# A change to a kernel

A Trainium2 kernel in raw Bass. Each change is traced through the code before it is run; then its result is given, and at the end why.

## The inputs

From the reference program:

~~~python
D_MODEL = 2048
BATCH = 1
SEQ = 256
DEPTH = 1
GRID_W = 64
CTX_LEN = 256
N_MIXERS = 3
N_MOD = 6
EPS = 1e-6
NEG_INF = -1e30
D_FF = 5632
FFN_CONV = 3
CHUNK = 128
A_WIDTH = 2 * D_MODEL
A_GROUPS = 16
NA_HEADS = 16
NA_HEAD_DIM = D_MODEL // NA_HEADS
NA_KH_MAX = 8
NA_KW = 16
RNN_WIDTH = D_MODEL
RNN_HEADS = 16
RNN_HEAD_DIM = RNN_WIDTH // RNN_HEADS
RNN_CONV = 4
RG_C = 8.0
N_A_LAYERS = (DEPTH + N_MIXERS - 1) // N_MIXERS
N_B_LAYERS = (DEPTH + N_MIXERS - 2) // N_MIXERS
N_C_LAYERS = (DEPTH + N_MIXERS - 3) // N_MIXERS
DEPTH_2 = 2
CHUNK_2 = 64
N_META = 16
ROPE_THETA = 500000.0
NORM_EPS = 1e-5
N_A_LAYERS_2 = DEPTH_2 // 2
N_B_LAYERS_2 = DEPTH_2 - N_A_LAYERS_2
A_HEADS = 8
A_HEAD_DIM = D_MODEL // (2 * A_HEADS)
A_ROT = A_HEAD_DIM // 4
A_QBLOCK = 128
B_HEAD_DIM = 64
B_Q_HEADS = D_MODEL // B_HEAD_DIM
B_KV_HEADS = 4
B_GROUP = B_Q_HEADS // B_KV_HEADS
B_ROT = B_HEAD_DIM // 4
WINDOW = 128
WINDOW_CHUNKS = WINDOW // CHUNK_2
_drawn_inputs = setup_inputs
def setup_inputs(seed=0):
    out = dict(first_inputs(seed))
    for name, value in second_inputs(seed + 1).items():
        if name != "x":
            out[name + "_2"] = value
    return out
def setup_inputs(seed=0):
    import zlib
    import numpy as np
    out = dict(_drawn_inputs(seed))
    spreads = {}
    factors = {'ffn_conv_b': 3.44,
     'a_norm_2': 3.418,
     'a_lambda_q2_2': 3.05,
     'a_subln_2': 6.989,
     'kv_norm_2': 8.0,
     'b_norm_2': 8.0,
     'b_sinks_2': 8.0,
     'final_norm_2': 2.751}
    for name, (base, spread) in spreads.items():
        noise = np.random.default_rng([zlib.crc32(name.encode()), seed]).standard_normal(out[name].shape)
        drawn = base * np.exp(spread * noise) if base else spread * noise
        out[name] = jnp.asarray(drawn.astype(out[name].dtype))
    for name, factor in factors.items():
        out[name] = (out[name] * factor).astype(out[name].dtype)
    return out
~~~

## The kernel

This version passes the check below. Parts that the changes do not touch are left out, as marked.

~~~python
from contextlib import ExitStack
import concourse.bass as bass
from concourse import mybir
F32 = mybir.dt.float32
F32R = mybir.dt.float32r
ALU = mybir.AluOpType
ACT = mybir.ActivationFunctionType
AX = mybir.AxisListType
P = 128
D = 2048
T = 256
NM = 16
L = T + NM
KT = D // P
EPS1, EPS2 = 1e-6, 1e-5
GW = 2 * D
FF = 5632
NF = FF // 512
FPARTS = ((0, 4), (4, 4), (8, 3))
AH = 128
BH = 64
NEG = -1e30
BLK = ((0, 128), (128, 16), (144, 128))
XB = (0, 2)
ITEM_KEYS = ((0, 144), (P, 16), (0, L))
ITEM_BLOCKS = ((0, 1), (1,), (0, 1, 2))
G_IN = 8
G_OUT = G_IN + 16
G_FFN = []
_g = G_OUT + 8
for _f0, _nf in FPARTS:
    G_FFN.append((_g, _g + 2 * _nf))
    _g += 3 * _nf
G_A = _g
G_GATE = G_A + 12
G_AOUT = G_GATE + 4
G_KV = G_AOUT + 4
G_B = G_KV + 1
G_BG = G_B + 4
G_BOUT = G_BG + 4
ITEMS = 24
ITEM_AT = (3, 7, 10, 14, 17, 21)
ROPE_AT = (9, 13, 16, 20)
QUAD_AT = tuple(12 + 3 * n for n in range(16))
Q_TURN_AT = (10, 20, 26, 35)
O_TURN_AT = (44, 50, 59, 66)
TURN_BANK = (2, 3, 4)
def quads(t, step):
    return [n for n, a in enumerate(QUAD_AT) if a + step == t]
def due(t, step, items=True, before=True):
    out = []
    for i, a in enumerate(ITEM_AT):
        if items and a + step == t:
            out.append((i, 1))
        if before and a + step == t + 24:
            out.append((i, 2))
    return out
KB = 1024
BASE = 16512
O_RAW, O_HI, O_LO = BASE, BASE + 32 * KB, BASE + 48 * KB
O_XT = BASE + 64 * KB
O_V = BASE + 98 * KB
O_W = BASE + 130 * KB
O_ACC = BASE + 164 * KB
O_H = BASE + 180 * KB
O_ADA = BASE + 196 * KB
O_S = BASE + 204 * KB
def at(G, t):
    return G + t // 8, t % 8
TILES0 = {"n1": 0, "n2": 16, "a": 32, "b": 48}
RS_AT = {"n1": 1, "v": 2, "n2": 3, "f": 4, "a": 5, "b": 6, "z": 7}
PART_AT = {"n2": 0, "f": 8, "b": 24, "z": 36}
DG_AT = {"n1": 1, "n2": 2, "a": 3, "b": 4}
def tiles_at(t, first):
    return range(6) if t == first else range(2 * t - 4, 2 * t - 2) if 4 < t < 10 else ()
class Own:
    def __init__(self, eng, sem, base=0):
        self.eng, self.sem, self.base, self.n = eng, sem, base, 0
    def __call__(self, ins):
        self.n += 1
        ins.then_inc(self.sem, 1)
        self.eng.wait_ge(self.sem, self.base + self.n)
def units_before(G):
    return 8 * G - 64
def program(nc, a, out):
    with ExitStack() as ctx:
        sems = {}
        def sem(name):
            if name not in sems:
                sems[name] = ctx.enter_context(nc.semaphore(name))
            return sems[name]
        def place(name, shape, off, dt=F32):
            return nc.alloc_sbuf_tensor_at(name, shape, dt, offset=off)
# ... lines 94 to 96 left out
        wlo = place("wlo", [P, 4, 2, 512], O_LO, F32R)
        xth = place("xth", [P, KT, T], O_XT, F32R)
        xtl = place("xtl", [P, KT, T], O_XT + 17408, F32R)
        xmh = place("xmh", [P, KT, L], O_XT, F32R)
        xml = place("xml", [P, KT, L], O_XT + 17408, F32R)
# ... lines 102 to 185 left out
        ps = ctx.enter_context(nc.psum_tensor("ps", [P, 8, 512], F32))
        C_C, C_G0, C_G1, C_AN, C_KVN, C_BN = (slice(16 * i, 16 * i + 16) for i in range(6))
        C_BS, C_SUB = 96, 112
        ld = [sem(f"slab{i}_loaded") for i in range(4)]
        ada_used = sem("ada01_used")
        hi_ready, lo_ready, unit_used = sem("hi_ready"), sem("lo_ready"), sem("unit_used")
# ... lines 192 to 202 left out
        def _(sp):
            def slab(G, q, w, k, col):
                if isinstance(G, int) and G == G_IN:
                    sp.wait_ge(ada_used, 4 * (G - 1) + q + 1)
                else:
                    sp.wait_ge(lo_ready, units_before(G) - 8 + 2 * q + 2)
                dst = raw[:, q].rearrange("p u k n -> p (u k) n")
                sp.dma_start(dst, tiles(w)[k][:, :, bass.ds(col, 512)]).then_inc(ld[q], 16)
            def chunk(G, w, k0, col):
                for q in range(4):
                    slab(G, q, w, k0 + q, col)
            sp.dma_start(crows[:, :], a["c"][0].rearrange("(r q) -> r q", q=P)).then_inc(sem("c_loaded"), 16)
            for j in range(2):
                for i0, loop in (((0, False), (1, True)) if j == 0 else ((0, True),)):
                    def four(i):
                        for q in range(4):
                            if loop:
                                sp.wait_ge(ada_used, 16 * j + 4 * i + q - 3)
                            src = ada_w[bass.ds(i * 512 + q * 128, 128), j * D:(j + 1) * D]
                            sp.dma_start(rawv[:, q], src).then_inc(ld[q], 16)
# ... lines 223 to 225 left out
                    else:
                        four(i0)
                        sp.dma_start(h[:, :, :], a["x"][0].rearrange("(b p) n -> p b n", p=P)).then_inc(sem("x_loaded"), 16)
            chunk(G_IN, w_in, 0, GW)
            with sp.Fori(1, 8) as c:
                chunk(G_IN + c, w_in, 0, c * 512 + GW)
            with sp.Fori(0, 8) as c:
                chunk(G_IN + 8 + c, w_in, 0, c * 512)
            with sp.Fori(0, 4) as n:
                for half in range(2):
# ... lines 236 to 273 left out
            def acc_start(j, slot, n):
                pool.memset(acc[:, slot], 0.0).then_inc(sem("acc_zeroed"), 1)
                pool.wait_ge(sem("acc_zeroed"), n + 1)
                if n:
                    pool.wait_ge(sem("acc_started"), 16 * n)
                pool.dma_start(acc[0:1, slot], ada_b[:, j * D:(j + 1) * D]).then_inc(sem("acc_started"), 16)
            def stream_ada(j, k0, start=0, end=KT):
                for first, loop in (((0, False), (1, True)) if k0 == 0 else ((start, True),)):
                    def two(k):
                        for half in range(2):
                            if loop:
                                pool.wait_ge(ada_step, 2 * k + 2 * k0 - 1 + half)
                            src = ada_w[bass.ds(k * P, P), j * D + half * 1024:j * D + half * 1024 + 1024]
                            pool.dma_start(ada[:, half], src).then_inc(al[half], 16)
# ... lines 288 to 292 left out
            def rsqrt(name, cin, cout, w, scale, eps, parts=P):
                x, y = st[0:parts, cin:cin + w], st[0:parts, cout:cout + w]
                pool.tensor_scalar(x, x, scale, eps, ALU.mult, ALU.add).then_inc(sem("rs1"), 1)
                pool.wait_ge(sem("rs1"), RS_AT[name] - (RS_AT[name] > RS_AT["a"]))
                pool.tensor_tensor(y, x, neghalf[0:parts, 0:w], ALU.pow).then_inc(sem("rs"), 1)
# ... lines 298 to 343 left out
        def _(act):
            def load(dst, src, name):
                act.dma_start(dst, src).then_inc(sem(name), 16)
            def cast(G, r, first=False):
                if r % 2 == 0:
                    act.wait_ge(ld[r // 2], G * 16 + 16)
                if not first:
                    act.wait_ge(unit_used, units_before(G) + (r - 3))
                act.activation(whi[:, r % 4], raw[:, r // 2, r % 2], ACT.Copy).then_inc(hi_ready, 1)
            def sums(name, srcs, cin):
                for b, src in enumerate(srcs):
                    w = src.shape[0]
                    if b:
                        act.wait_ge(sem("ss_" + name), b)
                    act.activation(junk[0:w, :], src, ACT.Square,
                                   accum_out=st[0:w, cin + b:cin + b + 1]).then_inc(sem("ss_" + name), 1)
            def part(name, n, srcs, i, col=64):
                nb = len(srcs)
                for b, src in enumerate(srcs):
                    w = src.shape[0]
                    if isinstance(i, int) and PART_AT[name] + i * nb + b == 0:
                        pass
                    else:
                        act.wait_ge(sem("part"), i * nb + (PART_AT[name] + b))
                    act.activation(ps[0:w, 7:8, :], src[:, bass.ds(n * 512, 512)].rearrange("p (o n) -> p o n", o=1),
                                   ACT.Square, accum_out=st[0:w, bass.ds(n * nb + (col + b), 1)])\
                       .then_inc(sem("part"), 1)
            def spread(name, t, dests, first=4):
                for k in tiles_at(t, first):
                    for e, (n, xh) in enumerate(dests):
                        i = k * len(dests) + e
                        act.wait_ge(sem("ntmp"), TILES0[name] + i + 1)
                        act.activation(xh[:, k, 0:n], ntmp[:, i % 2, 0:n], ACT.Copy).then_inc(sem("nh"), 1)
            act.wait_ge(sem("c_turned"), 1)
            act.activation(ccol[:, :], ps[:, 2, 0:KT], ACT.Silu).then_inc(sem("ccol_ready"), 1)
# ... lines 379 to 387 left out
            def v_out(c, par):
                act.wait_ge(unit_used, c * 8 + 8)
                for tok in range(2):
                    act.activation(v[:, bass.ds(c, 1), tok, :], ps[:, 2 * par + tok:2 * par + tok + 1, :],
                                   ACT.Gelu_apprx_tanh).then_inc(sem("v_ready"), 1)
                    act.wait_ge(sem("v_ready"), c * 2 + (tok + 1))
                    act.activation(utmp[:, None, :], v[:, bass.ds(c, 1), tok, :], ACT.Square,
                                   accum_out=st[:, bass.ds(c * 2 + (64 + tok), 1)]).then_inc(sem("ssv"), 1)
            def v_chunk(c, par, first=False):
                for r in range(8):
                    if isinstance(c, int):
                        spread("n1", c * 8 + r, [(T, xth)], 0)
                    if r == 3 and not first:
                        v_out(c - 1, 1 - par)
                    cast(G_IN + c, r, first and r < 4)
            def ws_load(c):
                load(wsr[:, :, :], a["a_w_s"][0].rearrange("g p q -> p g q")[:, bass.ds(c * 2, 2), :], "ws_loaded")
            def gv_load(c):
                load(gvb[:, :], a["a_g_v"][0:1, bass.ds(c * 512, 512)].broadcast_to([P, 512]), "gv_loaded")
# ... lines 407 to 413 left out
            def u_out(c, par):
                act.wait_ge(unit_used, c * 8 + 72)
                for tok in range(2):
                    act.activation(ut[:, tok], ps[:, 2 * par + tok, :], ACT.Gelu_apprx_tanh)\
                       .then_inc(sem("u_ready"), 1)
            def us_out(c):
                act.wait_ge(sem("us_turned"), c * 2 + 2)
                for tok in range(2):
                    act.activation(ush[:, bass.ds(c * 4, 4), tok * P:tok * P + P],
                                   ps[:, 6 + tok, :].rearrange("p (k q) -> p k q", q=P), ACT.Copy)\
                       .then_inc(sem("ush_ready"), 1)
            def u_chunk(c, par, first=False, last=False):
                for r in range(8):
                    if r == 3:
# ... lines 428 to 465 left out
            def out_chunk(n):
                for t in range(16):
                    if t == 5:
                        act.wait_ge(sem("resid"), n * 2)
                        part("n2", n - 1, [h[:, 0], h[:, 1]], n - 1)
                    cast(*at(G_OUT + n * 2, t))
# ... lines 472 to 474 left out
            for t in range(4):
                cast(G_FFN[0][0], t)
            act.wait_ge(sem("resid"), 8)
            part("n2", 3, [h[:, 0], h[:, 1]], 3)
            act.wait_ge(unit_used, units_before(G_OUT + 8))
            for i in range(3):
                load(crow[:, i, :], a["ffn_conv_w"][0, i].rearrange("(r q) -> r q", q=P), "crow_loaded")
            load(crow[:, 3, :], a["ffn_conv_b"][0].rearrange("(r q) -> r q", q=P), "crow_loaded")
            def taps(y, bank, blk, fsem):
                for n in range(4):
                    act.activation(y[:, n], ps[:, bank + n, 0:T], ACT.Identity, bias=cw[:, 3, bass.ds(blk + n, 1)],
                                   scale=cw[:, 1, bass.ds(blk + n, 1)]).then_inc(sem(fsem), 1)
            def value_out(F):
                act.wait_ge(unit_used, units_of(F) + 16)
                taps(yv, 4, F * 4 + 44, "yv_ready")
            def h_out(F, f):
                act.wait_ge(sem("hs_done"), F + 1)
                act.activation(hth[:, bass.ds(f * 4, 4), :], hs[:, :, :], ACT.Copy).then_inc(sem("hth_ready"), 1)
            for p, ((f0, nf), (gu, gd)) in enumerate(zip(FPARTS, G_FFN)):
                ubase = units_before(gu) - 16 * f0
                units_of = lambda F, ub=ubase: F * 16 + ub
                def pair(f, first=False):
                    F = f + f0
# ... lines 498 to 516 left out
                for t in range(8 * nf):
# ... lines 518 to 527 left out
                    if p == 2 and t in (10, 16, 22):
                        act.wait_ge(sem("resid_f"), 16 + 2 * (t // 6))
                        part("f", t // 6 - 1, [h[:, 0], h[:, 1]], 2 * (t // 6) - 2)
                    if p == 2 and t in (13, 19):
# ... lines 532 to 546 left out
            part("f", 2, [h[:, 0], h[:, 1]], 5, 80)
            act.wait_ge(sem("resid_f"), 24)
            part("f", 3, [h[:, 0], h[:, 1]], 6)
            act.wait_ge(sem("gained"), 4)
# ... lines 551 to 557 left out
            def banks_out(n, G, func, dst, done):
                for c in range(4):
                    if c < 3:
                        act.wait_ge(bank_done, n * 3 + (c + 1))
                    else:
                        act.wait_ge(unit_used, units_before(G))
                    act.activation(dst[:, c, :], ps[:, c, 0:L], func, scale=0.5 if func == ACT.Tanh else 1.0)\
                       .then_inc(sem(done), 1)
# ... lines 566 to 615 left out
            def gate_out(g):
                banks_out(12 + g, G_GATE + g + 1, ACT.Tanh, gth, "gth_ready")
            def oth_out(g):
                act.wait_ge(sem("g_prod"), g + 1)
                act.activation(oth[:, 4 * g:4 * g + 4, :], g2[:, :, :], ACT.Copy).then_inc(sem("oth_ready"), 1)
# ... lines 621 to 631 left out
            def y_out(j):
                banks_out(16 + j, G_AOUT + (j + 1), ACT.Copy, yt, "bank_read")
# ... lines 634 to 666 left out
            def pair_out(n, func, dst, done):
                for tok in range(2):
                    if tok == 0:
                        act.wait_ge(sem("pair_done"), n + 1)
                    else:
                        act.wait_ge(unit_used, units_before(G_B + n + 1))
                    act.activation(dst[:, tok, :], ps[:, tok, :], func, scale=0.5 if func == ACT.Tanh else 1.0)\
                       .then_inc(sem(done), 1)
# ... lines 675 to 720 left out
        def _(dve):
            def lo(G, r):
                dve.wait_ge(hi_ready, units_before(G) + (r + 1))
                dve.tensor_tensor(wlo[:, r % 4], raw[:, r // 2, r % 2], whi[:, r % 4].bitcast(F32),
                                  ALU.subtract).then_inc(lo_ready, 1)
            def ada_add(k, kt, half, slot):
                dve.wait_ge(al[half], k * 16 + 16)
                if not isinstance(k, int) or k:
                    dve.wait_ge(ada_step, k * 2 + (half - 1))
                y = acc[:, slot, half * 1024:half * 1024 + 1024]
                dve.scalar_tensor_tensor(out=y, in0=ada[:, half], scalar=ccol[:, bass.ds(kt, 1)], in1=y,
                                         op0=ALU.mult, op1=ALU.add).then_inc(ada_step, 1)
            def total(name, outs, col=64, end=None):
                nb = outs.shape[1]
                dve.wait_ge(sem("part"), PART_AT[name] + 4 * nb if end is None else end)
                dve.tensor_reduce(outs, st[:, col:col + 4 * nb].rearrange("p (n b) -> p b n", b=nb), AX.X,
                                  ALU.add).then_inc(sem("ss_" + ("a" if col == 80 else name)), 1)
            def diagonals(name, cols_widths):
                dve.wait_ge(sem("rs"), RS_AT[name])
                for i, (c, w) in enumerate(cols_widths):
                    d = dve.tensor_scalar(dg[0:w, i, 0:w], ident[0:w, 0:w], st[0:w, c:c + 1], None, ALU.mult)
                d.then_inc(sem("dg"), 1)
            def spread(name, t, dests, first=4):
                m = len(dests)
                def low(i):
                    n, xh, xl = dests[i % m][0:3]
                    k = i // m
                    dve.wait_ge(sem("nh"), TILES0[name] + i + 1)
                    dve.tensor_tensor(xl[:, k, 0:n], ntmp[:, i % 2, 0:n], xh[:, k, 0:n].bitcast(F32),
                                      ALU.subtract).then_inc(sem("nl"), 1)
# ... lines 751 to 771 left out
            for j in range(2):
                def four(i, j):
                    for q in range(4):
                        dve.wait_ge(ld[q], i * 16 + (64 * j + 16))
                        if not isinstance(i, int) or i + j + q:
                            dve.wait_ge(ada_used, i * 4 + (16 * j + q))
                        if isinstance(i, int) and q == 0:
                            dve.tensor_scalar(acc[:, j], rawv[:, q], ccol[:, 0:1], None, ALU.mult).then_inc(ada_used, 1)
                        else:
                            dve.scalar_tensor_tensor(out=acc[:, j], in0=rawv[:, q], scalar=ccol[:, bass.ds(i * 4 + q, 1)],
                                                     in1=acc[:, j], op0=ALU.mult, op1=ALU.add).then_inc(ada_used, 1)
# ... lines 783 to 799 left out
            def v_chunk(c):
                for r in range(8):
                    if isinstance(c, int):
                        spread("n1", c * 8 + r, n1_dests, 0)
                    if isinstance(c, int) and c + r == 0:
                        dve.wait_ge(sem("acc_started"), 16)
                    lo(G_IN + c, r)
                    if r % 2 == 0:
                        ada_add(c * 2 + r // 4, c * 2 + r // 4, r // 2 % 2, 0)
# ... lines 809 to 826 left out
            def us_lo(c):
                dve.wait_ge(sem("ush_ready"), c * 2 + 2)
                for tok in range(2):
                    dve.tensor_tensor(usl[:, bass.ds(c * 4, 4), tok * P:tok * P + P],
                                      ps[:, 6 + tok, :].rearrange("p (k q) -> p k q", q=P),
                                      ush[:, bass.ds(c * 4, 4), tok * P:tok * P + P].bitcast(F32),
                                      ALU.subtract).then_inc(sem("usl_ready"), 1)
            dve.wait_ge(sem("acc_started"), 32)
            def u_chunk(c, first=False):
                for r in range(8):
                    if first and r == 4:
# ... lines 838 to 851 left out
            def residual(n, par, gate, s, base):
                gy = gy1 if s == "resid" else gy2
                for tok in range(2):
                    y = ps[:, 2 * par + tok, :]
                    hc = h[:, tok, bass.ds(n * 512, 512)]
                    if gate is not None:
                        dve.tensor_tensor(gy[:, tok], y, gate[:, bass.ds(n * 512, 512)], ALU.mult)\
                           .then_inc(sem("gated_" + s), 1)
                        dve.wait_ge(sem("gated_" + s), n * 2 + (base + tok + 1))
                        y = gy[:, tok]
                    dve.tensor_tensor(hc, hc, y, ALU.add).then_inc(sem(s), 1)
# ... lines 863 to 899 left out
            dve.wait_ge(sem("acc_started"), 64)
            def side_taps(y, bank, blk, ysem, F, done):
                dve.wait_ge(sem(ysem), F * 4 + 4)
                for n in range(4):
                    dve.scalar_tensor_tensor(out=y[:, n, 1:T], in0=ps[:, bank + n, 0:T - 1],
                                             scalar=cw[:, 0, bass.ds(blk + n, 1)], in1=y[:, n, 1:T],
                                             op0=ALU.mult, op1=ALU.add).then_inc(sem("tap_" + ysem), 1)
                for n in range(4):
                    dve.wait_ge(sem("tap_" + ysem), F * 4 + (n + 1))
                    ins = dve.scalar_tensor_tensor(out=y[:, n, 0:T - 1], in0=ps[:, bank + n, 1:T],
                                                   scalar=cw[:, 2, bass.ds(blk + n, 1)], in1=y[:, n, 0:T - 1],
                                                   op0=ALU.mult, op1=ALU.add)
                ins.then_inc(sem(done), 1)
            def value_done(F):
                side_taps(yv, 4, F * 4 + 44, "yv_ready", F, "yv_done")
                dve.wait_ge(sem("yv_done"), F + 1)
                dve.wait_ge(sem("sg_ready"), F + 1)
                dve.tensor_tensor(hs[:, :, :], sg[:, :, :], yv[:, :, :], ALU.mult).then_inc(sem("hs_done"), 1)
            def h_lo(F, f):
                dve.wait_ge(sem("hth_ready"), F + 1)
                dve.tensor_tensor(htl[:, bass.ds(f * 4, 4), :], hs[:, :, :], hth[:, bass.ds(f * 4, 4), :].bitcast(F32),
                                  ALU.subtract).then_inc(sem("htl_ready"), 1)
            def gained(n):
                dve.wait_ge(sem("part"), PART_AT["f"] + 4 * n + 2)
                hc = h[:, :, n * 512:n * 512 + 512]
                dve.tensor_tensor(hc, hc, bcast[:, None, n * 512:n * 512 + 512].broadcast_to([P, 2, 512]),
                                  ALU.mult).then_inc(sem("gained"), 1)
            for p, ((f0, nf), (gu, gd)) in enumerate(zip(FPARTS, G_FFN)):
                def pair(f, first=False):
                    F = f + f0
                    for t in range(16):
                        if first and p and t == 3:
                            dve.wait_ge(unit_used, units_before(gu))
                            residual(3, 1, acc[:, 0], "resid_f", 8 * (p - 1))
                        if t == 3 and not first:
# ... lines 935 to 978 left out
            for i in range(2):
                own(dve.tensor_tensor(lamv[0:1, 4, :], lamv[0:1, 2 * i, :], lamv[0:1, 2 * i + 1, :], ALU.mult))
                own(dve.tensor_reduce(st[0:1, 114 + i:115 + i], lamv[0:1, 4, :], AX.X, ALU.add))
            dve.tensor_scalar(st[:, 112:114], cols[:, C_SUB:C_SUB + 2], 0.4, None, ALU.mult).then_inc(sem("lam_sum"), 1)
            diagonals("a", ((40, P), (38, NM), (41, P)))
            dve.wait_ge(sem("lam_exp"), 1)
            dve.wait_ge(sem("lam_sum"), 1)
            own(dve.tensor_tensor(st[0:1, 118:119], st[0:1, 117:118], st[0:1, 116:117], ALU.subtract))
            dve.tensor_scalar(st[0:1, 119:120], st[0:1, 118:119], -0.2, None, ALU.add).then_inc(sem("nlam"), 1)
            def rope(j, q):
                x = (qs, ks)[q // 2][0:32, q % 2 * 2:q % 2 * 2 + 2, :]
                n = j * 4 + q
                dve.wait_ge(sem("rot"), n + 1)
                if not isinstance(n, int) or n:
                    dve.wait_ge(sem("rope_done"), n)
                dve.tensor_tensor(rt2[:, :, :], ps[0:32, 4:6, 0:L], tabA[:, 1:2, :].broadcast_to([32, 2, L]),
                                  ALU.mult).then_inc(sem("rope_read"), 1)
                dve.tensor_tensor(x, x, tabA[:, 0:1, :].broadcast_to([32, 2, L]), ALU.mult).then_inc(sem("rope_own"), 1)
                dve.wait_ge(sem("rope_read"), n + 1)
                dve.wait_ge(sem("rope_own"), n + 1)
                dve.tensor_tensor(x, x, rt2[:, :, :], ALU.add).then_inc(sem("rope_done"), 1)
            def item_dve(t, j, items=True, before=True):
                for i, back in due(t, 4, items, before):
# ... lines 1002 to 1012 left out
                    own3(dve.tensor_reduce(st[:, 102:104], s, AX.X, ALU.max))
                    dve.tensor_scalar(st[:, 104:106], st[:, 102:104], -1.0, None, ALU.mult).then_inc(sem("a_max"), 1)
                for i, back in due(t, 4, items, before):
                    it, nk = (j - back) * 6 + i, ITEM_KEYS[i % 3][1]
# ... lines 1017 to 1025 left out
                for i, back in due(t, 9, items, before):
                    dve.wait_ge(sem("ors"), (j - back) * 6 + (i + 1))
                    dve.tensor_scalar(on[:, :], ps[:, 7, 0:256], st[:, 101:102], None, ALU.mult).then_inc(sem("a_on"), 1)
                for i, back in due(t, 10, items, before):
                    c0, w = BLK[i % 3]
                    dve.wait_ge(sem("a_oturned"), (j - back) * 6 + (i + 1))
                    for d in range(2):
                        dve.tensor_scalar(ot[:, bass.ds((j - back) * 4 + (2 * (i // 3) + d), 1), c0:c0 + w],
                                          ps[:, 7:8, 256 + d * P:256 + d * P + w], st[:, 112 + d:113 + d], None,
                                          ALU.mult).then_inc(sem("a_ot"), 1)
            def heads(j, items=True, before=True):
                for t in range(24):
                    if t == 0 and items:
                        rope(j - 1, 3)
                    if isinstance(j, int) and j == 1 and t in (2, 3):
                        hb = h[:, t - 2, :]
                        dve.tensor_scalar(hb, hb, st[:, 26 + t:27 + t], None, ALU.mult).then_inc(sem("x2_ready"), 1)
                    item_dve(t, j, items, before)
                    if not items and t == 12:
# ... lines 1045 to 1049 left out
                    if not items:
                        spread("a", t, [(L, xmh, xml, cols[:, C_AN], None)])
                    if items or t > 3:
                        lo(*at(G_A + j * 3, t))
            heads(0, False, False)
            heads(1, True, False)
            with dve.Fori(2, 4) as j:
                heads(j)
            def gate(g):
                for c in range(4):
                    dve.wait_ge(sem("gth_ready"), g * 4 + c + 1)
                    dve.scalar_tensor_tensor(out=g2[:, c, :], in0=gth[:, c, :], scalar=1.0, in1=ps[:, c, 0:L],
                                             op0=ALU.add, op1=ALU.mult).then_inc(sem("bank_read"), 1)
            def gate_times(g):
                dve.wait_ge(sem("bank_read"), (12 + g) * 4 + 4)
                dve.tensor_tensor(g2[:, :, :], g2[:, :, :], ot[:, 4 * g:4 * g + 4, :], ALU.mult).then_inc(sem("g_prod"), 1)
            def otl_out(g):
                dve.wait_ge(sem("oth_ready"), g + 1)
                dve.tensor_tensor(otl[:, 4 * g:4 * g + 4, :], g2[:, :, :], oth[:, 4 * g:4 * g + 4, :].bitcast(F32),
                                  ALU.subtract).then_inc(sem("g_done"), 1)
            for t in range(40):
# ... lines 1071 to 1078 left out
                else:
                    item_dve(t - 24, 5, items=False)
                if t % 8 == 4 and t > 8:
                    gate_times(t // 8 - 1)
# ... lines 1083 to 1086 left out
            def y_add(j):
                dve.wait_ge(sem("y_turned"), j + 1)
                for b, (c0, w) in enumerate(BLK):
                    hb = (h[:, 0], hm[0:NM], h[:, 1])[b]
                    hc = hb[:, bass.ds(j * 512, 512)]
                    dve.tensor_tensor(hc, hc, ps[0:w, 4 + b, :], ALU.add).then_inc(sem("y_added"), 1)
# ... lines 1093 to 1103 left out
            diagonals("b", ((52, P), (53, NM), (54, P)))
            b_dests = [(L, xmh, xml, cols[:, C_KVN], None), (T, bxh, bxl, cols[:, C_BN], None)]
            own4(dve.memset(maskB[:, :, :], 0.0))
            for p0, p1, c0, c1, b in ((0, 64, 64, 128, 0), (0, 64, 208, L, 1), (64, 128, 0, 64, 1)):
# ... lines 1108 to 1111 left out
            def rope_k():
                dve.wait_ge(sem("kk_raw"), 1)
                dve.wait_ge(sem("tabB_loaded"), 32)
                own4(dve.tensor_tensor(kt1[:, :, :], kk[:, 0:2, :], tabB[:, 0:1, :].broadcast_to([P, 2, L]), ALU.mult))
                dve.wait_ge(sem("rotb"), 1)
                own4(dve.tensor_tensor(kt2[:, :, :], ps[:, 4:6, 0:L], tabB[:, 1:2, :].broadcast_to([P, 2, L]), ALU.mult))
                dve.tensor_tensor(kk[:, 0:2, :], kt1[:, :, :], kt2[:, :, :], ALU.add).then_inc(sem("kk_ready"), 1)
                dve.wait_ge(sem("tabq_loaded"), 32)
            qv = qx[:, :, :].rearrange("p t (h d) -> p t h d", d=BH)
            def quad_dve(t):
                for n in quads(t, 4):
# ... lines 1123 to 1132 left out
                    own6(dve.tensor_tensor(st[:, 124:128], st[:, 120:124], sink, ALU.max))
                    own6(dve.tensor_scalar(st[:, 128:132], st[:, 124:128], -1.0, None, ALU.mult))
                    dve.tensor_tensor(st[:, 132:136], sink, st[:, 124:128], ALU.subtract).then_inc(sem("b_max"), 1)
                for n in quads(t, 5):
# ... lines 1137 to 1149 left out
            def rope_q(j, tok):
                own5 = Own(dve, sem("qrope_own"), j * 6 + tok * 3)
                own5(dve.tensor_tensor(rta[:, :, :], qv[:, tok, :, 0:16],
                                       tabq[:, tok, 0:1, :].broadcast_to([P, 8, 16]), ALU.mult))
                dve.tensor_tensor(rtb[:, :, 0:8], qv[:, tok, :, 8:16],
                                  tabq[:, tok, 1:2, 0:8].broadcast_to([P, 8, 8]), ALU.mult)
                own5(dve.tensor_tensor(rtb[:, :, 8:16], qv[:, tok, :, 0:8],
                                       tabq[:, tok, 1:2, 8:16].broadcast_to([P, 8, 8]), ALU.mult))
                own5(dve.tensor_tensor(qv[:, tok, :, 0:16], rta[:, :, :], rtb[:, :, :], ALU.add))
            def gb(j):
                for tok in range(2):
                    dve.wait_ge(sem("gb_ready"), j * 2 + tok + 1)
                    dve.scalar_tensor_tensor(out=gb2[:, tok, :], in0=gb1[:, tok, :], scalar=1.0, in1=ps[:, tok, :],
                                             op0=ALU.add, op1=ALU.mult).then_inc(sem("pair_read"), 1)
                dve.wait_ge(sem("pair_read"), j * 2 + 10)
                dve.tensor_tensor(gb2[:, :, :], gb2[:, :, :], ob[:, j, :, :], ALU.mult).then_inc(sem("gb_prod"), 1)
            def ob_lo(j):
                dve.wait_ge(sem("obh_ready"), j + 1)
                for tok in range(2):
                    ins = dve.scalar_tensor_tensor(
                        out=obl[:, 4 * j:4 * j + 4, tok * P:tok * P + P],
                        in0=ps[:, 5 + tok, :].rearrange("p (k q) -> p k q", q=P), scalar=0.5,
                        in1=obh[:, 4 * j:4 * j + 4, tok * P:tok * P + P].bitcast(F32), op0=ALU.mult, op1=ALU.subtract)
                ins.then_inc(sem("obl_ready"), 1)
            for t in range(72):
# ... lines 1175 to 1181 left out
                    tok = t % 8 - 4
                    dve.wait_ge(sem("pair_read"), n * 2 + tok + 1)
                    rope_q(n, tok)
                if n >= 4 and t % 8 == 3:
                    gb(n - 4)
                if n >= 4:
                    quad_dve(t)
                if t - 4 in O_TURN_AT:
                    ob_lo(O_TURN_AT.index(t - 4))
                lo(*at(G_B, t))
            for j in range(1, 4):
                for r in range(8):
                    if r == 3:
                        dve.wait_ge(unit_used, units_before(G_BOUT + j))
                        residual(j - 1, (j - 1) % 2, None, "resid_b", 0)
                    lo(G_BOUT + j, r)
            dve.wait_ge(unit_used, units_before(G_BOUT + 4))
            residual(3, 1, None, "resid_b", 0)
            total("z", st[:, 56:58])
            dve.wait_ge(sem("rs"), RS_AT["z"])
            dve.wait_ge(sem("bcast_loaded"), 32)
            for b in range(2):
                dve.scalar_tensor_tensor(out=h[:, b, :], in0=h[:, b, :], scalar=st[:, 60 + b:61 + b], in1=bcast[:, :],
                                         op0=ALU.mult, op1=ALU.mult).then_inc(sem("result_ready"), 1)
        @block.tensor
        def _(pe):
            def tok_unit(G, r, xh, xl, k0, bank, first, last, chunk=None):
                pe.wait_ge(lo_ready, units_before(G) + (r + 1))
                for tok in range(2):
                    if first and chunk:
                        pe.wait_ge(sem("pair_read"), chunk * 2 + tok - 1)
                    for i in range(2):
                        xs = [x[:, k0 + i, tok * P:tok * P + P] for x in (xh, xl)]
                        for n, (x, w) in enumerate(((0, whi), (0, wlo), (1, whi))):
                            mm = pe.matmul(ps[:, bank + tok, :], xs[x], w[:, r % 4, i, :],
                                           start=first and i == 0 and n == 0, stop=last and i == 1 and n == 2)
                    if last and tok == 0 and chunk is not None:
                        mm.then_inc(sem("pair_done"), 1)
                mm.then_inc(unit_used, 1)
            def chan_unit(G, r, xh, xl, n_tok, bank, first, last, chunk=None, counted=False):
                pe.wait_ge(lo_ready, units_before(G) + (r + 1))
                for c in range(4):
                    if first and chunk is not None:
                        pe.wait_ge(sem("bank_read"), chunk * 4 + (c - 3))
                    for i in range(2):
                        ws = [w[:, r % 4, i, c * P:c * P + P] for w in (whi, wlo)]
                        for n, (w, x) in enumerate(((0, xh), (0, xl), (1, xh))):
                            mm = pe.matmul(ps[:, bank + c, 0:n_tok], ws[w], x[:, 2 * r + i, 0:n_tok],
                                           start=first and i == 0 and n == 0, stop=last and i == 1 and n == 2)
                    if last and c < 3 and counted:
                        mm.then_inc(bank_done, 1)
                mm.then_inc(unit_used, 1)
            def turned_tile(name, k):
                if k == 0:
                    pe.wait_ge(sem("dg"), DG_AT[name])
                steps = 1 + (name == "b")
                if k >= 4:
                    pe.wait_ge(sem("ntmp"), TILES0[name] + steps * (k - 3))
                srcs = ((h[:, 0], 0, P), (h[:, 1], P, P))
                if name in "ab":
                    srcs = ((h[:, 0], 0, P), (hm[:, :], P, NM), (h[:, 1], P + NM, P))
                for d, (src, c0, w) in enumerate(srcs):
                    mm = pe.matmul(ps[:, 4 + k % 4, c0:c0 + w], src[0:w, k * P:k * P + P], dg[0:w, d, 0:w],
                                   start=True, stop=True)
                mm.then_inc(sem("nt"), 1)
            def normed(name, r):
                if r < 6:
                    turned_tile(name, 2 * r + 4)
                    turned_tile(name, 2 * r + 5)
                pe.wait_ge(sem("nl"), TILES0[name] + (1 + (name == "b")) * (2 * r + 2))
            def column(slot, bank, c0):
                for b in range(KT):
                    mm = pe.matmul(ps[:, bank, c0 + b:c0 + b + 1], acc[:, slot, b * P:b * P + P], ones[:, 0:1],
                                   start=True, stop=True)
                mm.then_inc(sem("mred"), 1)
            def row_all(slot, done):
                for n in range(4):
                    pe.matmul(ps[:, 4 + n, :], ones[:, :], acc[:, slot, n * 512:n * 512 + 512],
                              start=True, stop=True).then_inc(sem(done), 1)
            pe.wait_ge(sem("const_ready"), 3)
            pe.wait_ge(sem("c_loaded"), 16)
            pe.transpose(ps[:, 2, 0:16], crows[:, :], ident[0:16, 0:16]).then_inc(sem("c_turned"), 1)
            pe.wait_ge(sem("rows_loaded"), 16 * 8)
            pe.transpose(ps[:, 0, 0:96], rows[0:96, 0, :], ident[0:96, 0:96])
# ... lines 1266 to 1268 left out
            for k in range(4):
                turned_tile("n1", k)
            pe.wait_ge(ada_used, 32)
            column(1, 1, 16)
            def v_chunk(c, par, first=False):
                if not first:
                    pe.wait_ge(sem("v_ready"), c * 2 - 2)
                for r in range(8):
                    if first and par == 0:
                        normed("n1", r)
                    tok_unit(G_IN + c, r, xth, xtl, 2 * r, 2 * par, r == 0, r == 7)
            v_chunk(0, 0, True)
            v_chunk(1, 1, True)
            with pe.Fori(1, 4) as i:
                v_chunk(i * 2, 0)
                v_chunk(i * 2 + 1, 1)
            def mix(c):
                pe.wait_ge(sem("wsc_ready"), c * 2 + 2)
                pe.wait_ge(sem("v_ready"), 16)
                for tok in range(2):
                    for g in range(2):
                        mm = pe.matmul(ps[:, 4 + tok, g * 256:g * 256 + 256], wsc[:, tok, g, :],
                                       v[:, bass.ds(c, 1), tok, g * 256:g * 256 + 256].rearrange("p o n -> p (o n)"),
                                       start=True, stop=True)
                    mm.then_inc(sem("mixed"), 1)
            def us_turn(c):
                for tok in range(2):
                    pe.wait_ge(sem("us_done"), c * 2 + (tok + 1))
                    for k in range(4):
                        mm = pe.transpose(ps[:, 6 + tok, k * P:k * P + P], us[:, tok, k * P:k * P + P], ident[:, :])
                    mm.then_inc(sem("us_turned"), 1)
            def u_chunk(c, par, first=False):
                if first:
                    pe.wait_ge(sem("v_ready"), 14)
                    pe.wait_ge(ada_step, 32)
                    row_all(0, "m2_spread")
                else:
                    pe.wait_ge(sem("u_ready"), c * 2 - 2)
                for r in range(8):
                    if r == 1:
                        pe.wait_ge(sem("ws_loaded"), c * 16 + 16)
                        if first:
                            pe.wait_ge(sem("m2b_ready"), 4)
                        else:
                            pe.wait_ge(sem("usl_ready"), c * 2 - 2)
                        for g in range(2):
                            mm = pe.transpose(ps[:, 6, g * P:g * P + P], wsr[:, g, :], ident[:, :])
                        mm.then_inc(sem("ws_turned"), 1)
                    if r == 4 and not first:
                        pe.wait_ge(sem("wsc_ready"), c * 2 + 2)
                        us_turn(c - 1)
                    if r == 5:
                        mix(c)
                    tok_unit(G_IN + 8 + c, r, xth, xtl, 2 * r, 2 * par, r == 0, r == 7)
            u_chunk(0, 0, True)
            pe.wait_ge(sem("v_ready"), 16)
            u_chunk(1, 1)
            with pe.Fori(1, 4) as i:
                u_chunk(i * 2, 0)
                u_chunk(i * 2 + 1, 1)
            for n in range(4):
                if n == 0:
                    pe.wait_ge(sem("u_ready"), 14)
                elif n == 1:
                    pe.wait_ge(sem("u_ready"), 16)
                else:
                    pe.wait_ge(sem("resid"), 2 * n - 2)
                for t in range(16):
                    if n == 0 and t == 4:
                        pe.wait_ge(sem("wsc_ready"), 16)
                        us_turn(7)
                    if n == 0 and t == 8:
                        pe.wait_ge(ada_step, 64)
                        column(1, 4, 0)
                    if n == 0 and t % 2 == 0:
                        pe.wait_ge(sem("usl_ready"), t + 2)
                    tok_unit(*at(G_OUT, 16 * n + t), ush, usl, 2 * t, 2 * (n % 2), t == 0, t == 15)
            pe.wait_ge(sem("crow_loaded"), 64)
            for i in range(4):
                mm = pe.transpose(ps[:, 0, 88 * i:88 * i + 88], crow[:, i, :], ident[0:88, 0:88])
            mm.then_inc(sem("conv_turned"), 1)
            pe.wait_ge(ada_step, 96)
            column(1, 1, 0)
            for k in range(4):
                turned_tile("n2", k)
            pe.wait_ge(sem("cw_ready"), 1)
            for p, ((f0, nf), (gu, gd)) in enumerate(zip(FPARTS, G_FFN)):
                def pair(f, first=False):
                    F = f + f0
                    if first:
                        if p == 0:
                            pe.wait_ge(sem("gain_n2"), 1)
                        else:
                            pe.wait_ge(sem("resid_f"), 8 * p)
                    else:
                        pe.wait_ge(sem("yg_done"), F)
                    for r in range(8):
                        if first and p == 0:
                            normed("n2", r)
                        chan_unit(gu + f * 2, r, xth, xtl, T, 0, r == 0, r == 7)
                    if first and p == 0:
                        pass
                    elif first and p == 1:
                        pe.wait_ge(sem("m5b_ready"), 4)
                        pe.wait_ge(sem("yv_done"), F)
                    else:
                        pe.wait_ge(sem("yv_done"), F)
                    for r in range(8):
                        chan_unit(gu + f * 2 + 1, r, xth, xtl, T, 4, r == 0, r == 7)
                pair(0, True)
                with pe.Fori(1, nf) as f:
                    pair(f)
                for t in range(8 * nf):
                    n, r = t // (2 * nf), t % (2 * nf)
                    if r == 0 and n < 2:
                        pe.wait_ge(sem("yg_done"), f0 + nf)
                    elif r == 0:
                        pe.wait_ge(sem("resid_f"), 8 * p + 2 * n - 2)
                    if p == 0 and t == 6:
                        pe.wait_ge(sem("yv_done"), nf)
                        pe.wait_ge(ada_step, 128)
                        row_all(0, "m5_spread")
                    if n == 0 and r % 2 == 0:
                        pe.wait_ge(sem("htl_ready"), f0 + r // 2 + 1)
                    tok_unit(*at(gd, t), hth, htl, 2 * r, 2 * (n % 2), r == 0, r == 2 * nf - 1)
            pe.wait_ge(sem("gained"), 4)
            pe.wait_ge(sem("meta_loaded"), 16)
            for k in range(4):
                turned_tile("a", k)
            def item_pe(t, j, items=True, before=True):
                for i, back in due(t, 3, items, before):
                    it, b = (j - back) * 6 + i, i % 3
                    pe.wait_ge(sem("a_w"), it + 1)
                    for kb in ITEM_BLOCKS[b]:
                        kc, w = BLK[kb]
                        k0 = ITEM_KEYS[b][0]
                        mm = pe.transpose(ps[0:w, 6, kb * P:kb * P + P], wd[:, kc - k0:kc - k0 + w], ident[:, :])
                    mm.then_inc(sem("a_wturned"), 1)
                for i, back in due(t, 6, items, before):
# ... lines 1408 to 1440 left out
            def rotates(j):
                return not isinstance(j, int) or j < 4
# ... lines 1443 to 1455 left out
            def heads(j, items=True, before=True):
                for t in range(24):
# ... lines 1458 to 1465 left out
                    if t in ROPE_AT:
                        swap_halves(j, ROPE_AT.index(t))
                    chunk = None if isinstance(j, int) and j * 3 + t // 8 == 0 else j * 3 + t // 8
                    chan_unit(*at(G_A + j * 3, t), xmh, xml, L, 0, t % 8 == 0, t % 8 == 7, chunk, True)
            pe.wait_ge(sem("resid_f"), 24)
            heads(0, False, False)
            heads(1, True, False)
            with pe.Fori(2, 4) as j:
                heads(j)
            for t in range(40):
                if t < 24:
                    item_pe(t, 4)
                else:
                    item_pe(t - 24, 5, items=False)
                if t < 32:
                    chan_unit(*at(G_GATE, t), xmh, xml, L, 0, t % 8 == 0, t % 8 == 7, 12 + t // 8, True)
                else:
                    if t % 2 == 0:
                        pe.wait_ge(sem("g_done"), (t - 32) // 2 + 1)
                    chan_unit(*at(G_GATE, t), oth, otl, L, 0, t % 8 == 0, t % 8 == 7, 12 + t // 8, True)
            def y_turn(j):
                if not isinstance(j, int) or j:
                    pe.wait_ge(sem("y_added"), j * 3)
                pe.wait_ge(sem("bank_read"), j * 4 + 68)
                for b, (c0, w) in enumerate(BLK):
                    for i in range(4):
                        mm = pe.transpose(ps[0:w, 4 + b, i * P:i * P + P], yt[:, i, c0:c0 + w], ident[:, :])
                mm.then_inc(sem("y_turned"), 1)
            def out_chunk(j):
                for r in range(8):
                    if r == 3:
                        y_turn(j - 1)
                    chan_unit(G_AOUT + j, r, oth, otl, L, 0, r == 0, r == 7, j + 16, True)
            out_chunk(1)
            with pe.Fori(2, 4) as j:
# ... lines 1501 to 1505 left out
            for r in range(8):
                normed("b", r)
                chan_unit(G_KV, r, xmh, xml, L, 0, r == 0, r == 7)
            pe.wait_ge(sem("kk_raw"), 1)
            pe.wait_ge(sem("tabB_loaded"), 32)
# ... lines 1511 to 1513 left out
            for b, (c0, w) in enumerate(BLK):
                bank, col = ((6, 0), (6, 256), (7, 0))[b]
                for i in range(2):
                    mm = pe.transpose(ps[0:w, bank, col + i * P:col + i * P + P], kk[:, 2 + i, c0:c0 + w], ident[:, :])
            mm.then_inc(sem("vb_turned"), 1)
            def quad_pe(t):
# ... lines 1520 to 1538 left out
                for n in quads(t, 0):
                    j, tok, half = n // 4, n // 2 % 2, n % 2
                    nk = (144, L)[tok]
                    pe.wait_ge(sem("qtb_ready"), len([x for x in Q_TURN_AT if x < t]))
                    if t > O_TURN_AT[0]:
                        pe.wait_ge(sem("obl_ready"), len([x for x in O_TURN_AT if x < t]))
                    for i in range(4):
                        p0 = 64 * (i % 2)
# ... lines 1547 to 1549 left out
            def turn(src, done):
                for tok in range(2):
                    for i in range(4):
                        mm = pe.transpose(ps[:, 5 + tok, i * P:i * P + P], src[:, tok, i * P:i * P + P], ident[:, :])
                mm.then_inc(sem(done), 1)
            for t in range(72):
# ... lines 1556 to 1562 left out
                if t in Q_TURN_AT:
                    pe.wait_ge(sem("qrope_own"), Q_TURN_AT.index(t) * 6 + 6)
                    turn(qx, "q_turned")
                if t in O_TURN_AT:
                    pe.wait_ge(sem("gb_prod"), O_TURN_AT.index(t) + 1)
                    turn(gb2, "ob_turned")
                if t < 64:
# ... lines 1570 to 1579 left out
USED = ("x", "c", "ada_w", "ada_b", "norm_g", "ffn_w_up", "ffn_conv_w", "ffn_conv_b", "ffn_w_down", "a_w_in",
# ... lines 1581 to 1587 left out
    def angles(rot):
        inv = (500000.0 ** (-np.arange(0, rot, 2, dtype=np.float32) / rot)).astype(np.float32)
        return pos.astype(np.float32)[None, :] * inv[:, None]
# ... lines 1591 to 1610 left out
def kernel(**inputs):
# ... lines 1612 to 1616 left out
    for name, x in [(n, inputs[n]) for n in USED] + list(rope_constants().items()):
        x = np.ascontiguousarray(x)
        arrays[f"in_{name}"] = x
        aps[name] = nc.dram_tensor(f"in_{name}", x.shape, mybir.dt.from_np(x.dtype), kind="ExternalInput").ap()
    out = nc.dram_tensor("out", (1, T, D), F32, kind="ExternalOutput").ap()
# ... lines 1622 to 1625 left out
~~~

## The check

Each version is built for the chip and then run in the instruction-level simulator with its race detector on. The run must end, and the outputs must be finite and agree with the reference within bounds. A version can fail by a data race, a semaphore race, a deadlock, NaN or inf, wrong values, a read of memory that it has not written, or a refusal by the build. The simulator fills memory that was never written with NaN and refuses most reads of bytes that still belong to an earlier tile.

## Change 1, to the kernel above

~~~diff
--- before.py
+++ after.py
@@ -42,8 +42,8 @@
 ITEM_AT = (3, 7, 10, 14, 17, 21)
 ROPE_AT = (9, 13, 16, 20)
 QUAD_AT = tuple(12 + 3 * n for n in range(16))
-Q_TURN_AT = (10, 20, 26, 35)
-O_TURN_AT = (44, 50, 59, 66)
+Q_TURN_AT = (10, 20, 29, 38)
+O_TURN_AT = (44, 53, 59, 66)
 TURN_BANK = (2, 3, 4)
 def quads(t, step):
     return [n for n, a in enumerate(QUAD_AT) if a + step == t]
@@ -1218,11 +1218,13 @@
                     if last and tok == 0 and chunk is not None:
                         mm.then_inc(sem("pair_done"), 1)
                 mm.then_inc(unit_used, 1)
-            def chan_unit(G, r, xh, xl, n_tok, bank, first, last, chunk=None, counted=False):
+            def chan_unit(G, r, xh, xl, n_tok, bank, first, last, chunk=None, counted=False, resid=None):
                 pe.wait_ge(lo_ready, units_before(G) + (r + 1))
                 for c in range(4):
                     if first and chunk is not None:
                         pe.wait_ge(sem("bank_read"), chunk * 4 + (c - 3))
+                    if first and resid is not None and c > 1:
+                        pe.wait_ge(sem("resid_f"), resid + (c - 3))
                     for i in range(2):
                         ws = [w[:, r % 4, i, c * P:c * P + P] for w in (whi, wlo)]
                         for n, (w, x) in enumerate(((0, xh), (0, xl), (1, xh))):
@@ -1359,13 +1361,14 @@
                         if p == 0:
                             pe.wait_ge(sem("gain_n2"), 1)
                         else:
-                            pe.wait_ge(sem("resid_f"), 8 * p)
+                            pe.wait_ge(sem("resid_f"), 8 * p - 2)
                     else:
                         pe.wait_ge(sem("yg_done"), F)
                     for r in range(8):
                         if first and p == 0:
                             normed("n2", r)
-                        chan_unit(gu + f * 2, r, xth, xtl, T, 0, r == 0, r == 7)
+                        chan_unit(gu + f * 2, r, xth, xtl, T, 0, r == 0, r == 7,
+                                  resid=8 * p if first and p else None)
                     if first and p == 0:
                         pass
                     elif first and p == 1:
~~~

### Trace

1. The hunks, in order.
 - Constants: `Q_TURN_AT` entries 2 and 3 go from 26, 35 to 29, 38; `O_TURN_AT` entry 1 goes from 50 to 53. This touches PSUM banks 5 and 6 (`turn`), `qx`, `gb2`, `qrope_own`, `gb_prod`, `qtb_ready`, `obl_ready`.
 - `chan_unit` gains `resid` and, on a first unit, a wait on `resid_f` for c = 2 and 3 (banks 2 and 3).
 - `pair`: the first-pair wait for p > 0 falls from `8 * p` to `8 * p - 2`, and the first unit is given `resid=8 * p`.

2. Who increments `resid_f`? `residual(n, par, gate, "resid_f", base)` on the Vector queue, once per tok, with `y = ps[:, 2 * par + tok, :]`. A part has four column chunks, hence 8 increments. For p=1, chunks 0 to 2 of part 0 give 1..6, and `residual(3, 1, acc[:, 0], "resid_f", 8 * (p - 1))` gives 7 and 8. With par = 1 that last call reads bank 2 (tok 0), then bank 3 (tok 1).

3. Are the new thresholds right per bank? For p=1 the initial wait is 6, so chunk 2, whose par is 2 % 2 = 0 by the PE's `2 * (n % 2)`, has released banks 0 and 1. At c=2 the wait is 8 + (2-3) = 7: bank 2 has been read. At c=3 it is 8: bank 3 has been read. For p=2 the numbers are 14, 15, 16, matching the later ACT count `16 + 2 * (t // 6)`. The increment sits on the add; where a gate exists, the PSUM read is the multiply, and `gated_resid_f` is waited on before that add. Each bank is therefore released after its read.

4. Could an increment be taken for another? All `resid_f` increments come from one strict FIFO engine, so they arrive in the order 7, 8. The two values name distinct tok passes, and no clear appears. No semaphore race arises here.

5. Can PE stop halfway through unit 0 for ever? DVE reaches `residual(3, 1, ...)` at t == 3, after lo of units 0, 1, 2. These need casts 0..2 of `gu`, whose ACT waits are `units_before(G) + (r - 3)`, at most `units_before(gu) - 1`: units already finished. DVE then waits `unit_used >= units_before(gu)`, the end of the previous down product, which PE passed before this pair. Unit 0's own `unit_used` increment is not needed. cast 3 needs exactly `units_before(gu)`, also met. The residual finishes and PE resumes, so this hunk holds no cycle.

6. Did the old wait for `8 * p` protect anything else? Banks 4..7 in the value half still wait on `yv_done` (and `m5b_ready` for p=1). PE reads `xth`/`xtl`, not `h`, in this half. `hth` is not written by PE. Banks 0 and 1 are written while DVE reads 2 and 3: different banks, which the Trainium skill's PSUM page allows at the same time. Each c starts its own group with `start` in its own bank, so the clearing of written-bits over one bank cannot reach a neighbouring group.

7. Python side: `first` and `p` are static, so `resid` is 8 or 16 or None. Inside `pe.Fori(1, nf)` `first` is False and `resid` is None. Other callers leave the default.

8. Do the quads still get their queries? QUAD_AT is 12, 15, ..., 57; head group j starts at 12 + 12j. PE waits `qtb_ready >= len([x for x in Q_TURN_AT if x < t])`. For j=2, t=36: turns 10, 20, 29 count 3. For j=3, t=48: 4. For j=1, t=24: 2. Each group has its turn. At t=27 the count is now 2 instead of 3, still enough for j=1.

9. Is rotated `qx` ready, and not overwritten? rope_q(n, tok) is consistent with t = 8(n+1)+4+tok: chunk 2 at 28, 29, chunk 3 at 36, 37. PE at t=29 waits `qrope_own >= 18`, which DVE reaches in its t=29; lo through 28 needs cast 28, which needs 25 units, and PE has finished 29. At 38 the wait is 24, reached in DVE's t=37. Both leave more slack than 26 and 35 did. ACT's refill of `qx` and its `q_turned` wait are left out. By the pattern, chunk 3's output would fall near t=35, after the turn at 29; chunk 4 goes to the gate instead.

10. Does a later copy of the turned queries overwrite something? Copies now land later. Chunk 2's turn at 29 comes after j=0's last quad (21); chunk 3's at 38 comes after j=1's last (33). Moving the copies later widens the distance from the earlier readers of what they overwrite. The copy lines are left out, so their storage is not guessed at.

11. Output turn 1: `gb(1)` runs at DVE t=51, and PE at 53 waits `gb_prod >= 2`. `gb2` is rewritten by `gb(2)` at DVE t=59. `ob_lo(1)` now runs at DVE t=57 and waits `obh_ready >= 2`, which belongs to the copy of the turned bank. `gb(2)` follows it on the same queue, so the turn's read of `gb2` is ordered before the rewrite by that wait, as far as the printed lines show.

12. Can PE at t=54 wait on itself? Quad n=14 waits `obl_ready >= 2`, needing DVE at t=57. lo through 56 needs cast 56, hence 53 units; PE has completed 54. The printed `quads(57, 4)` and `quads(57, 5)` need starts 53 and 52, neither a quad. `quads(56, 5)` is the quad at 51, already issued. The old pair 50/51 with DVE at 54 has the same residue modulo 3: quads(54, 4) and (54, 5) are empty too. Likewise 29, 38 and 53 are all 2 mod 3, like 26, 35 and 50, so each keeps its phase against every quad step.

13. Banks 5 and 6: may a turn overwrite scores not yet read? The score banks and most of `quad_pe` are left out. The turn's own waits give little: at 53, DVE has passed only 51, while quad 51's maximum is at DVE 55. The retained turn at 44 has DVE passed only 43, with quad 42's maximum at 46, so that wait does not imply the read either; whatever orders it lies in unseen lines keyed on the quad phase, which is unchanged. After a turn, the next quad (30, 39, 54) waits on the copy: counts 3, 4 and obl 2. That closes the reuse afterwards.

14. Weighing: the riskiest new access is PE's early write of banks 0 to 3 while residual 3 is pending. It is closed by `pe.wait_ge(sem("resid_f"), resid + (c - 3))` together with the initial `8 * p - 2`. The schedule shift keeps the phase and adds slack at the producers; only left-out ACT and quad lines remain as risk. The forecast is a pass.

Verdict before the run: it passes the check (chance of passing: 87 in 100).

### Result

The version passed the check.

## Why change 1 passed

A near version failed with a data race:

~~~text
PsumBankConflict: PSUM bank conflict (core 0): DVE READ(ps) and the earlier PE WRITE(ps) both use PSUM bank 2, partitions 0-31, and nothing orders them: the earlier instruction is PE instruction #4497 and engine DVE is only synchronized with PE instructions through #4479.
Prior Instruction I-12553 :  PE Matmult out=[dt.float32@ps_set+1024:[[4096, 128], [1, 256]]] in=[dt.float32r@xth_53_set+256:[[4096, 128], [1, 256]], dt.float32r@wlo_52_set+768:[[4096, 128], [1, 128]]] start_tensor_calc=False stop_tensor_calc=False tile_size=(128, 128) tile_position=(0, 0) 
[cut]
~~~

From that version to this one:

~~~diff
--- before.py
+++ after.py
@@ -43,6 +43,6 @@
 ROPE_AT = (9, 13, 16, 20)
 QUAD_AT = tuple(12 + 3 * n for n in range(16))
-Q_TURN_AT = (10, 20, 26, 35)
-O_TURN_AT = (44, 50, 59, 66)
+Q_TURN_AT = (10, 20, 29, 38)
+O_TURN_AT = (44, 53, 59, 66)
 TURN_BANK = (2, 3, 4)
 def quads(t, step):
@@ -1225,5 +1225,5 @@
                         pe.wait_ge(sem("bank_read"), chunk * 4 + (c - 3))
                     if first and resid is not None and c > 1:
-                        pe.wait_ge(sem("resid_f"), resid + 2 * (c - 3))
+                        pe.wait_ge(sem("resid_f"), resid + (c - 3))
                     for i in range(2):
                         ws = [w[:, r % 4, i, c * P:c * P + P] for w in (whi, wlo)]
@@ -1308,5 +1308,5 @@
                     pe.wait_ge(sem("u_ready"), c * 2 - 2)
                 for r in range(8):
-                    if r == 2:
+                    if r == 1:
                         pe.wait_ge(sem("ws_loaded"), c * 16 + 16)
                         if first:
~~~

The easiest place to break is PE's early start on banks 2 and 3 while `residual(3, 1, acc[:, 0], "resid_f", 8 * (p - 1))` still reads them. Each tok adds one to `resid_f`. For p=1 chunks 0 to 2 bring it to 6, bank 2 (tok 0) makes it 7 and bank 3 (tok 1) makes it 8. The entry wait `8 * p - 2` is 6, which covers only banks 0 and 1. `resid + (c - 3)` then demands 7 before bank 2 and 8 before bank 3; for p=2 the three values are 14, 15 and 16.

The near version has `resid + 2 * (c - 3)`. At c=2 that is 6, already met on entry, so bank 2 may be written before its read; at c=3 it is still 8. The message matches: `ps_set+1024` is bank 2 at 512 floats a bank, `wlo_52_set+768` is i=1, c=2 of slot 0, and PSUM bank 2 is named against a DVE read. That the read is the residual's gating multiply is likely.

The deciding rule is the PSUM page's: two engines must not access one bank and quadrant at once. The simulator enforces it through ordering. The step constants and the `r == 2` in `u_chunk` also differ, but the message does not point at them.

On a chip. No chip run of this version is shown, and a pass in the simulator leaves that open.

The trace in hindsight. The forecast was right. Step 3 decided it, with the counts of step 2: 6 on entry, 7 for bank 2, 8 for bank 3. The near version's failure is the case that step 3 excludes. Steps 9, 10, 11 and 13 rest partly on left-out lines: the refill of `qx`, the storage of the turned copies, and the score banks beside banks 5 and 6. The pass shows that the race detector found nothing unordered there in the simulator, without showing which lines order them.

To carry over. When one wait for a whole residual is split into waits per PSUM bank, count the increments in the reader's order and check that each bank's threshold includes the increment that follows its own read.
